# A change to a kernel

A Trainium2 kernel in raw Bass. Each change is traced through the code before it is run; then its result is given, and at the end why.

## The inputs

From the reference program:

~~~python
D_MODEL = 1024
BATCH = 1
SEQ = 256
DEPTH = 2
N_MEM = 256
D_MIX = D_MODEL
CONV_HEADS = 4
CONV_DIM = D_MIX // 4
CONV_WIDTH = 3
REC_HEADS = 4
REC_DIM = D_MIX // 2
REC_HEAD_DIM = REC_DIM // REC_HEADS
REC_EXPAND = 128
REC_FDIM = REC_HEADS * REC_EXPAND
CHUNK = 64
POOL_DIM = D_MIX - CONV_DIM - REC_DIM
POOL_WINDOWS = (2, 4, 8, 16)
POOL_GROUP = POOL_DIM // len(POOL_WINDOWS)
D_IN = 3 * CONV_DIM + 2 * REC_FDIM + 2 * REC_DIM + POOL_DIM
CA_HEADS = 4
CA_HEAD_DIM = D_MODEL // CA_HEADS
D_FF = 2816
ALPHA = (2.0 * DEPTH) ** 0.25
BETA = (8.0 * DEPTH) ** -0.25
LN_EPS = 1e-5
RMS_EPS = 1e-6
GRID_W = 64
CTX_LEN = 256
N_MIXERS = 2
N_HEADS = 8
N_KV_HEADS = 2
HEAD_DIM = D_MODEL // N_HEADS
KV_REP = N_HEADS // N_KV_HEADS
QKV_DIM = (N_HEADS + 2 * N_KV_HEADS) * HEAD_DIM
Q_BLOCK = 128
WINDOW = 128
ROPE_THETA = 10000.0
NEG_INF = -1e30
N_WINDOW_LAYERS = DEPTH // N_MIXERS
PEER_HEADS = 8
PEER_TOPK = 16
N_KEYS = 128
N_EXPERTS = N_KEYS * N_KEYS
PEER_QDIM = 256
def setup_inputs(seed=0):
    out = dict(first_inputs(seed))
    for name, value in second_inputs(seed + 1).items():
        if name != "x":
            out[name + "_2"] = value
    return out
def setup_inputs(seed=0):
    import zlib
    import numpy as np
    out = dict(_drawn_inputs(seed))
    spreads = {}
    factors = {'rec_norm_g': 8.0,
     'pool_scale': 7.025,
     'norm1_gain_2': 8.0,
     'norm2_gain_2': 4.326,
     'q_norm_gain_2': 8.0,
     'k_norm_gain_2': 8.0,
     'attn_sinks_2': 8.0}
    for name, (base, spread) in spreads.items():
        noise = np.random.default_rng([zlib.crc32(name.encode()), seed]).standard_normal(out[name].shape)
        drawn = base * np.exp(spread * noise) if base else spread * noise
        out[name] = __import__('jax').numpy.asarray(drawn.astype(out[name].dtype))
    for name, factor in factors.items():
        out[name] = (out[name] * factor).astype(out[name].dtype)
    return out
~~~

## The kernel

This version passes the check below. Parts that the changes do not touch are left out, as marked.

~~~python
from contextlib import ExitStack, contextmanager
import numpy as np
import concourse.bass as bass
from concourse import mybir
F32 = mybir.dt.float32
BF16 = mybir.dt.bfloat16
U32 = mybir.dt.uint32
U8 = mybir.dt.uint8
ALU = mybir.AluOpType
ACT = mybir.ActivationFunctionType
AX = mybir.AxisListType.X
P = 128
D = 1024
KT = D // P
T = 256
NB = T // P
L = 2
# ... lines 18 to 24 left out
CA_SCALE = 256.0 ** -0.5
HEADS = 8
GROUPS = 2
# ... lines 28 to 31 left out
PEER_H = 8
TOPK = 16
SLOTS = PEER_H * TOPK
LOWEST = -3.0e38
NEG = -1e30
# ... lines 37 to 52 left out
DIAGS = 3
N_PAIRS = NB * SLOTS
PEER_PARTS = ((0, 0, 2, (0,) * 15),
              (0, 2, 4, (0,) * 15),
              (0, 4, 8, (0, 0, 0, 0, 2) + (2,) * 5 + (1, 2, 2, 2, 1)),
              (1, 0, 8, (7,) * 5 + (5,) * 5 + (3, 5, 5, 5, 2)))
# ... lines 59 to 64 stand in the diff
EARLY_DOTS = 8
LEVEL_DOTS = 3
SEARCH_DOTS = (0, 0, 2, 2, 2, 2, 4, 4, 4, 4, 4, 4, 6, 5, 5, 5, 5, 5, 5, 6, 7, 3)
MORE_EARLY = FF_SLOTS - sum(SEARCH_DOTS)
LATE_DOTS = SLOTS - FF_SLOTS - EARLY_DOTS - 8 * LEVEL_DOTS
MIX_SUMS = 8, 16, 16
assert sum(MIX_SUMS) + FF_SLOTS == SLOTS
CONSTS = dict(ident=128, mean_d=128, rot=128, cos=256, sin=256, rcount=512, restart=256,
              iota=16)
FIRST = dict(ln_g=32, ln_b=32, conv_w=6, lb=4, omlb=4, norm_g=4, pool_scale=2, pool_w=256)
SECOND = dict(ada_b=L * 48, gain1=L * 8, gain2=L * 8, q_gain=L, k_gain=L, sinks=8, c=16)
# ... lines 76 to 82 left out
class Lane:
    def __init__(self, eng, refills=()):
        self.eng, self.refills, self.loops, self.count = eng, refills, [], {}
    def begin(self, name):
        return 0 if name in self.refills else AHEAD.get(name, 0)
    def now(self, sem, back=0):
        v = self.count.setdefault(sem.name, self.begin(sem.name)) - back
        for reg, per in self.loops:
            if per.get(sem.name):
                v = reg * per[sem.name] + v
        return v
    def skip(self, sem, by):
        self.count[sem.name] = self.count.get(sem.name, self.begin(sem.name)) + by
    def next(self, sem, by=1):
        self.skip(sem, by)
        return self.now(sem)
    def adds(self, sem, by=1):
        self.skip(sem, by)
        return by
# ... lines 102 to 112 left out
def program(nc, a, out):
    with ExitStack() as ctx:
        def sems(names):
            return [ctx.enter_context(nc.semaphore(n)) for n in names.split()]
        (consts_in, window_in, vecs_in, masks_in, x_in, mem_in, ctx_in, subk_in) = sems(
            "consts_in window_in vecs_in masks_in x_in mem_in ctx_in subk_in")
        (chunk_done, gate_done, up_done, down_done) = sems(
            "chunk_done gate_done up_done down_done")
        (silu_done, hidden_done, resid_done, mean_done, centred_done, square_done, var_done, std_done,
         scaled_done, h_done) = sems(
            "silu_done hidden_done resid_done mean_done centred_done square_done var_done std_done "
            "scaled_done h_done")
        (layer_vecs, lb_max, lb_exp, eps_set, zeros_set) = sems(
            "layer_vecs lb_max lb_exp eps_set zeros_set")
        (z_done, f_done, log_done, decay_done, exp_done, qk_done, level_done, level_taken, o_done,
         o_square_done, o_ms_done, o_std_done) = sems(
            "z_done f_done log_done decay_done exp_done qk_done level_done level_taken o_done o_square_done "
            "o_ms_done o_std_done")
        (pooled_sums, pool_mm_done, pooled_done, conv_done, rec_done) = sems(
            "pooled_sums pool_mm_done pooled_done conv_done rec_done")
        (cs_done, cmax_done, cexp_done, cprob_done, cpt_done, cpt_taken, co_done, co_taken) = sems(
            "cs_done cmax_done cexp_done cprob_done cpt_done cpt_taken co_done co_taken")
        (c_silu, c_rows_in, c_rows_silu, ada_used, ada_taken, ada_done, mods_done) = sems(
            "c_silu c_rows_in c_rows_silu ada_used ada_taken ada_done mods_done")
        (sq2_done, ms2_done, std2_done, norm2_done, mod2_done) = sems(
            "sq2_done ms2_done std2_done norm2_done mod2_done")
        (qkv_taken, qk_sq_done, qk_ms_done, qk_std_done, rot_done, rot_taken, roped) = sems(
            "qkv_taken qk_sq_done qk_ms_done qk_std_done rot_done rot_taken roped")
        (s_done, s_max, sink_exp, s_exp, s_prob, pt_done, pt_taken, pv_done, pv_taken, x_added) = sems(
            "s_done s_max sink_exp s_exp s_prob pt_done pt_taken pv_done pv_taken x_added")
        (tm_done, tm_taken, pq_taken, sc_done, sc_taken, top_ready, top_exp, idx_done) = sems(
# ... lines 144 to 151 stand in the diff
            "pool_pause dve_pause dve_step stored")
        weights_in = sems(" ".join(f"weights_{s}" for s in range(WR)))
        rows_in = sems(" ".join(f"rows_{s}" for s in range(GR)))
        pairs_in = sems(" ".join(f"pairs_{s}" for s in range(PAIRS)))
        ff_in = [sems(f"{part}_in_0 {part}_in_1") for part in ("gate", "up", "down")]
        ada_in = sems(" ".join(f"ada_in_{s}" for s in range(GR)))
        ff_done = [gate_done, up_done, down_done]
        def sb(name, cols, dt=F32):
            return ctx.enter_context(nc.sbuf_tensor(name, [P, cols], dt))
# ... lines 161 to 167 left out
        x_t = view(sb("x_t", KT * T), 0, KT, T)
        mem_tile = sb("mem_t", KT * T)
        mem_t = view(mem_tile, 0, KT, T)
        window = view(mem_tile, 0, NB, T)
# ... lines 172 to 178 left out
        keys_t = view(sb("keys_t", GROUPS * 2 * T), 0, GROUPS, 2 * T)
# ... lines 180 to 192 left out
        gains = view(sb("gains", L * 2 * 8 * 2), 0, L, 2, 8, 2)
# ... lines 194 to 198 left out
        wts = sb("wts", SLOTS)
# ... lines 200 to 205 left out
        eps = sb("eps", 2)
        cond = sb("cond", 2 * KT)
        std = sb("std", T)
# ... lines 209 to 211 left out
        def const(name, *dims):
            at, n = cc[name]
            return view(consts, at, *(dims or (n,)))
# ... lines 215 to 220 stand in the diff
        resid = view(arena, 0, KT, T)
        mix = view(arena, 0, KT, T)
        sq = view(arena, 2048, KT, T)
        z_f, z_q, z_g = (view(arena, 2048 + 1024 * i, REC_H, T) for i in range(3))
        z_h, z_c, z_b = (view(arena, 5120 + 512 * i, 2, T) for i in range(3))
        v_tm = view(arena, 6656, NB, 2, T)
# ... lines 227 to 230 left out
        ca_pt = view(arena, 9728, NB, CA_H, P)
        qk = [[view(arena, 10752 + 2048 * i + 1024 * j, 4, T) for j in range(2)] for i in range(2)]
        ca_k = view(arena, 10752, KT, T)
        ca_v = view(arena, 12800, CA_H, NB, T)
# ... lines 235 to 243 left out
        sq2 = view(arena, 0, KT, T)
# ... lines 245 to 247 left out
        h2 = view(arena, 2048, KT, T)
# ... lines 249 to 272 left out
        ps_a = ctx.enter_context(nc.psum_tensor("ps_a", [P, 2048], F32))
        ps_b = ctx.enter_context(nc.psum_tensor("ps_b", [P, 1024], F32))
        ps_c = ctx.enter_context(nc.psum_tensor("ps_c", [P, 512], F32))
# ... lines 276 to 279 left out
        def _(eng):
            sp = Lane(eng, ("chunk_done", "gate_done", "up_done", "down_done"))
# ... lines 282 to 284 left out
            def chunk_loads(src, at, n):
                def load(s, row):
                    eng.wait_ge(chunk_done, sp.next(chunk_done))
                    eng.dma_start(wring[:, s, :], row).then_inc(weights_in[s], sp.adds(weights_in[s], 16))
# ... lines 289 to 297 left out
            def ff_loads(tile, ft, part):
                eng.wait_ge(ff_done[part], sp.next(ff_done[part]))
# ... lines 300 to 316 left out
            eng.dma_start(x_t, a["x_t"]).then_inc(x_in, 16)
# ... lines 318 to 350 left out
            chunk_loads(a["second_w"], LAYER_1 + ADA_CHUNKS + 8, 4)
            eng.wait_ge(chunk_done, sp.now(chunk_done))
# ... lines 353 to 361 stand in the diff
            G = nc.gpsimd
            def pause():
                eng.sem_inc(pool_pause, 1)
            def gather(table, where, at=0, n=SLOTS):
# ... lines 366 to 396 left out
            for done in ff_done:
                eng.wait_ge(done, po.next(done, L * 2 * FT))
            for l in range(L):
                for n in range(N_PAIRS):
# ... lines 401 to 404 left out
                    if l or n >= PAIRS:
                        eng.wait_ge(pair_used, po.next(pair_used))
# ... lines 407 to 412 left out
        def _(eng):
            pe = Lane(eng)
            mm = nc.tensor.matmul
# ... lines 416 to 443 left out
            def mean_of(src, bank, weights, ready, n_ready):
                for k in range(KT):
                    if k % (KT // n_ready) == 0:
                        eng.wait_ge(ready, pe.next(ready))
                    ins = mm(bank, weights, src[:, k, :], start=k == 0, stop=k == KT - 1)
                return ins
            def ada(n):
                per = {f"weights_{s}": 32 for s in range(WR)}
                with pe.loop(n // (2 * WR), chunk_done=2 * WR, ada_taken=2, ada_done=1, **per) as i:
# ... lines 453 to 459 left out
                    for half in range(2):
                        eng.wait_ge(ada_taken, pe.next(ada_taken))
                        for q in range(4):
                            ins = mm(ps_d[:, bass.ds(i * 16 + half * 8 + 2 * q, 2)], ada_row[half][0:2, q * P:(q + 1) * P],
                                     ident[0:2, 0:2], start=True, stop=True)
                    ins.then_inc(ada_done, pe.adds(ada_done))
            def mod_row_part(bank, s0, s1):
                for s in range(s0, s1):
                    w = chunk(s)
                    for k in range(2):
                        ins = mm(ps_b[0:2, bank * 512:(bank + 1) * 512], cond[:, 4 * s + 2 * k:4 * s + 2 * k + 2],
                                 w[:, k * 512:(k + 1) * 512], start=s + k == 0, stop=(s, k) == (WR - 1, 1))
                    ins.then_inc(chunk_done, pe.adds(chunk_done))
                if s1 == WR:
# ... lines 474 to 481 stand in the diff
                def stats(n, g):
                    eng.wait_ge(qk_sq_done, pe.next(qk_sq_done))
                    if n >= 2:
                        eng.wait_ge(qk_std_done, pe.next(qk_std_done))
                    mm(ps_a[:, (g % 2) * 512:(g % 2 + 1) * 512], mean_d, view(arena, 9216 + 512 * g, 512),
                       start=True, stop=True).then_inc(qk_ms_done, pe.adds(qk_ms_done))
                    eng.wait_ge(qkv_taken, pe.next(qkv_taken))
                    if rope:
                        if n >= 2:
                            eng.wait_ge(rot_taken, pe.next(rot_taken))
                        mm(ps_a[:, 1024 + (g % 2) * 512:1024 + (g % 2 + 1) * 512], rot, view(arena, 4096 + 512 * g, 512),
                           start=True, stop=True).then_inc(rot_done, pe.adds(rot_done))
                for n, g in enumerate(groups):
                    if g == 1:
                        mod_row_free()
                    fm_group(2 * g, ps_b[:, (g % 2) * 512:(g % 2 + 1) * 512], h2, None if n else mod_ready)
                    if n:
                        stats(n - 1, groups[n - 1])
                tm_group(2, ps_b[:, 512:1024], h2)
                stats(len(groups) - 1, groups[-1])
                eng.wait_ge(qkv_taken, pe.next(qkv_taken))
                pe.skip(qk_std_done, min(len(groups), 2))
                pe.skip(rot_taken, 2 if rope else 0)
            def attention(blocks, windowed):
                n, units = len(blocks) * P, NB * GROUPS
                eng.wait_ge(roped, pe.next(roped))
                def unit_scores(u):
                    b, g = u // GROUPS, u % GROUPS
                    if u:
                        eng.wait_ge(s_exp, pe.next(s_exp))
                    for r in range(REP):
# ... lines 513 to 520 stand in the diff
                unit_scores(0)
                for u in range(units):
                    if u + 1 < units:
                        unit_scores(u + 1)
                    eng.wait_ge(s_prob, pe.next(s_prob))
                    for j in blocks:
                        if u or j >= 2:
                            eng.wait_ge(pt_taken, pe.next(pt_taken))
                        for r in range(REP):
                            ins = mm((ps_c, ps_d)[j % 2][:, r * P:(r + 1) * P], probs[u % 2][:, r, j * P:(j + 1) * P],
# ... lines 531 to 545 left out
            def peer_scores(l, rows=False):
# ... lines 547 to 549 left out
                for k in range(KT):
                    eng.wait_ge(mod2_done, pe.next(mod2_done))
                for b in range(NB):
                    for g in range(PQ_CHUNKS // WR):
# ... lines 554 to 564 left out
                        for t in range(WR):
                            w = chunk(t)
                            for k in range(KT):
                                ins = mm(ps_b[:, (g % 2) * 512 + t * P:(g % 2) * 512 + (t + 1) * P],
                                         w[:, k * P:(k + 1) * P], h2[:, k, b * P:(b + 1) * P],
# ... lines 570 to 574 left out
                    for j in range(2 * PEER_H):
                        ins = mm(ps_a[:, j * N_KEYS:(j + 1) * N_KEYS], pq_t[:, j, b * P:(b + 1) * P],
                                 subk[:, l, j % 2, :], start=True, stop=True)
                    ins.then_inc(sc_done, pe.adds(sc_done))
                eng.wait_ge(sc_taken, pe.next(sc_taken))
            def weighted_sums(l):
# ... lines 581 to 586 stand in the diff
                    elif n == CTX_STATS:
                        eng.wait_ge(qk_sq_done, pe.next(qk_sq_done))
                        mm(ps_d[:, :], mean_d, view(arena, 9216 + 512 * 4, 512), start=True, stop=True).then_inc(
                            qk_ms_done, pe.adds(qk_ms_done))
                        eng.wait_ge(qkv_taken, pe.next(qkv_taken, 2))
                        pe.skip(qk_std_done, 1)
                for n in range(N_PAIRS):
                    b = n // SLOTS
                    if n % SLOTS == 0:
                        for j in range(2):
                            mm(ps_a[:, b * D + j * 512:b * D + (j + 1) * 512], zeros[:, 0:P], zeros[:, :], start=True,
                               stop=False, skip_group_check=True)
                    at = l * N_PAIRS + n
                    eng.wait_ge(diag_done, pe.next(diag_done))
                    for k in range(KT):
# ... lines 602 to 607 stand in the diff
            def finish():
                eng.wait_ge(pout_done, pe.next(pout_done, NB))
                for k in range(KT):
                    for b in range(NB):
                        ins = nc.tensor.transpose(acc_t[:, k, b * P:(b + 1) * P], h_tm[:, b, k * P:(k + 1) * P], ident)
# ... lines 613 to 620 left out
            rms()
# ... lines 622 to 633 left out
            def feed_forward(h_ready):
                for j in range(4):
                    mm(ps_a[:, j * 512:(j + 1) * 512], zeros[:, 0:P], zeros[:, :], start=True, stop=False,
                       skip_group_check=True)
# ... lines 638 to 666 left out
            def layer_norm():
                mean_of(resid, ps_c[:, 0:T], mean_d, resid_done, 4).then_inc(mean_done, pe.adds(mean_done))
                mod_row_part(1, 0, 1)
                mean_of(sq, ps_d[:, 0:T], mean_d, square_done, 4).then_inc(var_done, pe.adds(var_done))
# ... lines 671 to 676 left out
            for l in range(L):
# ... lines 678 to 690 left out
                def level(i):
# ... lines 692 to 695 left out
                    for b in range(NB if i < 8 else 1):
                        for h in range(REC_H):
                            ks = slice(b * P, (b + 1) * P)
# ... lines 699 to 749 left out
                for b in range(NB):
                    eng.wait_ge(cprob_done, pe.next(cprob_done))
                    for m in range(NB):
                        for h in range(CA_H):
                            ins = nc.tensor.transpose((ps_c, ps_d)[m][:, h * P:(h + 1) * P],
                                                      ca_e[b][:, h, m * P:(m + 1) * P], ident)
# ... lines 756 to 759 left out
                    for h in range(CA_H):
                        for c in range(2):
                            for m in range(NB):
                                ins = mm(ps_b[:, (2 * h + c) * P:(2 * h + c + 1) * P],
# ... lines 764 to 768 left out
                layer_norm()
                feed_forward(h_take)
# ... lines 771 to 777 stand in the diff
                    nc.tensor.transpose(ps_d[:, 0:2 * ADA_CHUNKS], mod_tm[0:2 * ADA_CHUNKS, :],
                                        ident[0:2 * ADA_CHUNKS, 0:2 * ADA_CHUNKS]).then_inc(ada_done, pe.adds(ada_done))
                    eng.wait_ge(x_final, pe.next(x_final, KT))
                qkv([0, 1, 2, 3, 4], True)
                eng.wait_ge(mods_done, 2 * L)
# ... lines 783 to 790 left out
        @block.scalar
        def _(eng):
# ... lines 793 to 819 stand in the diff
                    eng.wait_ge(mod_row_out[i % 2], ac.now(mod_row_out[i % 2]))
                if i >= CTX_MOD_ROWS:
# ... lines 822 to 827 left out
            def qkv(l, groups, first_block, deviations=True):
                def deviation(g):
                    eng.wait_ge(qk_ms_done, ac.next(qk_ms_done))
                    act(view(arena, 9216 + 512 * g, 512), ps_a[:, (g % 2) * 512:(g % 2 + 1) * 512], ACT.Sqrt,
                        scale=D / P, bias=eps[:, 1:2]).then_inc(qk_std_done, ac.adds(qk_std_done))
                for n, g in enumerate(groups):
# ... lines 834 to 836 left out
                    act(view(arena, 9216 + 512 * g, 512), bank, ACT.Square).then_inc(qk_sq_done, ac.adds(qk_sq_done))
                    act(view(arena, 4096 + 512 * g, 512), bank, ACT.Copy, scale=gain).then_inc(
# ... lines 839 to 846 left out
            def attention(blocks, sink):
                n, units = len(blocks) * P, NB * GROUPS
                def exps(u):
# ... lines 850 to 852 left out
                    for r in range(REP):
                        ins = act(probs[u % 2][:, r, 0:n], ps_a[:, r * 512:r * 512 + n], ACT.Exp, scale=SCALE,
                                  bias=stats[:, 4 + r:5 + r], accum_out=stats[:, 8 + r:9 + r])
                    ins.then_inc(s_exp, ac.adds(s_exp))
                exps(0)
                for u in range(units):
# ... lines 859 to 861 left out
                    for j in blocks:
                        eng.wait_ge(pt_done, ac.next(pt_done))
                        act(pt[:, j, :], (ps_c, ps_d)[j % 2][:, :], ACT.Copy).then_inc(pt_taken, ac.adds(pt_taken))
# ... lines 865 to 896 left out
            def weighted_sums(l):
                def gelus(n0, n1):
                    for n in range(n0, n1):
                        eng.wait_ge(dot_done, ac.next(dot_done))
                        act(wts[:, n % SLOTS:n % SLOTS + 1], dots[:, n % SLOTS:n % SLOTS + 1],
                            ACT.Gelu_apprx_tanh).then_inc(slot_gelu, ac.adds(slot_gelu))
                        if l == 0:
                            ctx_piece(n)
                def ctx_piece(n):
                    if n == CTX_RMS:
                        eng.wait_ge(x_final, ac.now(x_final))
                        squares(ctx_t)
                    elif n == CTX_STD:
                        deviation()
                    elif n == CTX_MOD:
# ... lines 912 to 917 stand in the diff
                            bias=eps[:, 1:2]).then_inc(qk_std_done, ac.adds(qk_std_done))
                at = 0
# ... lines 920 to 924 left out
                gelus(at, N_PAIRS)
# ... lines 926 to 968 left out
            def layer_norm(n):
                for j in range(4):
                    eng.wait_ge(centred_done, ac.next(centred_done))
                    act(
                        sq[:, 2 * j:2 * j + 2, :], resid[:, 2 * j:2 * j + 2, :], ACT.Square).then_inc(
                            square_done, ac.adds(square_done))
                eng.wait_ge(var_done, ac.next(var_done))
                act(std[:, :], ps_d[:, 0:T], ACT.Sqrt, bias=eps[:, 0:1]).then_inc(std_done, ac.adds(std_done))
                for k in range(KT):
                    if k % 2 == 0:
                        eng.wait_ge(scaled_done, ac.next(scaled_done))
                    act(x_t[:, k, :], resid[:, k, :], ACT.Identity, scale=vec(cur, fc, "ln_g", n * KT + k),
                                         bias=vec(cur, fc, "ln_b", n * KT + k)).then_inc(h_done, ac.adds(h_done))
            for l in range(L):
# ... lines 983 to 1017 left out
                for j in range(2):
                    act(view(arena, 8704 + 512 * j, 512), ps_a[:, 1024 + 512 * j:1536 + 512 * j],
                                                ACT.Square).then_inc(o_square_done, ac.adds(o_square_done))
                group(14, ca_v[:, 2])
                eng.wait_ge(o_ms_done, ac.next(o_ms_done))
                act(view(arena, 9728, 1024), ps_a[:, 0:1024], ACT.Sqrt, scale=D / P,
                                          bias=eps[:, 1:2]).then_inc(o_std_done, ac.adds(o_std_done))
# ... lines 1025 to 1037 left out
                for b in range(NB):
                    eng.wait_ge(cmax_done, ac.next(cmax_done))
                    for h in range(CA_H):
                        ins = act(ca_e[b][:, h, :], ps_a[:, b * 1024 + h * T:b * 1024 + (h + 1) * T], ACT.Exp,
                                  scale=CA_SCALE, bias=stats[:, 24 + 4 * b + h:25 + 4 * b + h],
                                  accum_out=stats[:, 32 + 4 * b + h:33 + 4 * b + h])
                    ins.then_inc(cexp_done, ac.adds(cexp_done))
                for b in range(NB):
                    if b:
                        eng.wait_ge(co_done, ac.now(co_done))
                    for m in range(NB):
                        eng.wait_ge(cpt_done, ac.next(cpt_done))
                        act(ca_pt[:, m, :, :], (ps_c, ps_d)[m][:, :], ACT.Copy).then_inc(cpt_taken, ac.adds(cpt_taken))
# ... lines 1051 to 1055 left out
                ac.skip(chunk_done, KT)
# ... lines 1057 to 1061 left out
            for l in range(L):
                if l == 0:
                    eng.wait_ge(h_done, ac.now(h_done))
                    rms(x_t, 0, 0, 0)
                    eng.wait_ge(mod_row_out[1], ac.now(mod_row_out[1]))
# ... lines 1067 to 1073 stand in the diff
                weighted_sums(l)
        @block.vector
        def _(eng):
            ve = Lane(eng, ("down_done",))
            V = nc.vector
            def bcast(ap, *shape):
                return ap.to_broadcast([P, *shape])
            def modulation(l, part, product):
                at = sc_["ada_b"][0] + ADA_CHUNKS * l + 24 * part
                V.tensor_tensor(mods[:, l, 24 * part:24 * part + 24], product, bcast(second[:, at:at + 24].unsqueeze(2), 24, 2),
# ... lines 1084 to 1086 left out
                V.scalar_tensor_tensor(gains[:, l, part], mods[:, l, 24 * part + 8:24 * part + 16, :], 1.0,
                                       bcast(second[:, at:at + 8].unsqueeze(2), 8, 2), ALU.add, ALU.mult).then_inc(
# ... lines 1089 to 1091 left out
            def ada_tiles(n):
                for j in range(tiles_done[0], min(tiles_done[0] + n, FIRST_ADA)):
# ... lines 1094 to 1098 left out
                        if c == 0:
                            ins.then_inc(dve_step, ve.adds(dve_step))
                    eng.wait_ge(dve_step, ve.now(dve_step))
# ... lines 1102 to 1114 stand in the diff
                    raw, r = qk_raw[:, 2 * g:2 * g + 2, :], qk_r[:, 2 * g:2 * g + 2, :]
                    out = qk_n[:, 2 * g:2 * g + 2, :] if g < 4 else keys_t[:, :, key_at:key_at + T]
                    eng.wait_ge(qkv_taken, ve.next(qkv_taken))
                    ada_tiles(tiles)
                    eng.wait_ge(qk_std_done, ve.next(qk_std_done))
                    V.reciprocal(r, r).then_inc(dve_step, ve.adds(dve_step))
                    if rope:
                        eng.wait_ge(rot_done, ve.next(rot_done))
                        V.tensor_tensor(raw, raw, bcast(cos.unsqueeze(1), 2, T), ALU.mult).then_inc(
                            dve_step, ve.adds(dve_step))
                        V.tensor_tensor(out, view(ps_a, 1024 + (g % 2) * 512, 2, T), bcast(sin.unsqueeze(1), 2, T),
# ... lines 1126 to 1136 left out
            def attention(blocks, windowed, tiles=0):
                n = len(blocks) * P
                for u in range(NB * GROUPS):
# ... lines 1140 to 1162 left out
                    V.reciprocal(stats[:, 20:24], stats[:, 8:12]).then_inc(dve_step, ve.adds(dve_step))
# ... lines 1164 to 1166 left out
                    V.tensor_tensor(over_sum[u % 2], bcast(ident.unsqueeze(1), REP, P),
                                    bcast(stats[:, 20:24].unsqueeze(2), REP, P), ALU.mult).then_inc(
                        s_prob, ve.adds(s_prob))
                ve.skip(pt_done, 2 * len(blocks))
            def gated_add(x, ps, l, part, who, added, ready=None):
                for k in range(KT):
                    if ready is not None and k % 2 == 0:
                        eng.wait_ge(ready, ve.next(ready, 2))
                    V.scalar_tensor_tensor(x[:, k, :], ps[:, k, :], mods[:, l, 24 * part + 16 + k, who:who + 1],
                                           x[:, k, :], ALU.mult, ALU.add).then_inc(added, ve.adds(added))
            def best_step(step, values, left, top, at):
                if step == 2:
                    return V.match_replace(left, top[:, 0:8], values, LOWEST)
                src, best = (values, slice(0, 8)) if step < 2 else (left, slice(8, 16))
# ... lines 1181 to 1196 left out
            def expert_ids(l, b, part, h0=0, h1=PEER_H, split=False):
# ... lines 1198 to 1202 left out
                if part == 0:
# ... lines 1204 to 1212 left out
                    for c in range(2):
                        V.tensor_copy(place[c][:, s0:s1], pos_u[:, (1 + c) * SLOTS + s0:(1 + c) * SLOTS + s1]).then_inc(
# ... lines 1215 to 1255 left out
            def gate_experts(b, h0=0, h1=PEER_H):
# ... lines 1257 to 1261 left out
                V.reciprocal(over, total).then_inc(dve_step, ve.adds(dve_step))
# ... lines 1263 to 1312 left out
                V.tensor_tensor(wts[:, :], wts[:, :], gate, ALU.mult).then_inc(dve_step, ve.adds(dve_step))
                eng.wait_ge(dve_step, ve.now(dve_step))
# ... lines 1315 to 1320 stand in the diff
                                               x_final, ve.adds(x_final))
            def weighted_sums(l):
                def dot(n):
                    at = l * N_PAIRS + n
                    arrived = pairs_in[at % PAIRS]
                    eng.wait_ge(arrived, ve.next(arrived, 16))
                    if at >= 2:
                        eng.wait_ge(dot_done, ve.now(dot_done, 1))
                    V.scalar_tensor_tensor(products[n % 2], pairs[:, at % PAIRS, 0, :], 1.0, h_tm[:, n // SLOTS, :],
                                           ALU.mult, ALU.mult, accum_out=dots[:, n % SLOTS:n % SLOTS + 1]).then_inc(
                                               dot_done, ve.adds(dot_done))
                def diag(n):
                    at, s = l * N_PAIRS + n, n % SLOTS
                    eng.wait_ge(slot_gelu, ve.next(slot_gelu))
                    if at >= DIAGS:
                        eng.wait_ge(pair_used, ve.next(pair_used))
                    V.tensor_scalar(diags[:, at % DIAGS, :], ident, wts[:, s:s + 1], gates[:, n // SLOTS, s:s + 1],
                                    ALU.mult, ALU.mult).then_inc(diag_done, ve.adds(diag_done))
# ... lines 1339 to 1346 stand in the diff
                            ve.skip(chunk_done, 4)
                            qk_norm([4], False, 0)
                        if n == ADD_FIRST:
                            eng.wait_ge(pair_used, ve.now(pair_used, -(DIAGS - (ADD_FIRST - SLOTS))))
                            gated_add_block(l, 0)
                at = 0
                for p, (b, h0, h1, after) in enumerate(PEER_PARTS):
# ... lines 1354 to 1372 left out
                        at += after[10 + part]
                    if p >= EARLY_PARTS:
# ... lines 1375 to 1382 stand in the diff
            eng.wait_ge(dve_step, ve.now(dve_step))
            V.memset(eps[:, 1:2], RMS_EPS).then_inc(eps_set, ve.adds(eps_set))
# ... lines 1385 to 1389 left out
            raw = [vec(first, fc, "lb", l * n_first, 4) for l in range(L)]
# ... lines 1391 to 1398 left out
            V.reciprocal(lbs[:, 20:24], lbs[:, 16:20]).then_inc(dve_step, ve.adds(dve_step))
# ... lines 1400 to 1501 left out
            def layer_norm(wait=0):
# ... lines 1503 to 1510 left out
                for j in range(4):
                    V.tensor_tensor(
                        resid[:, 2 * j:2 * j + 2, :], resid[:, 2 * j:2 * j + 2, :],
                        bcast(ps_c[:, 0:T].unsqueeze(1), 2, T), ALU.subtract).then_inc(
                            centred_done, ve.adds(centred_done))
                eng.wait_ge(std_done, ve.next(std_done))
                V.reciprocal(std[:, :], std[:, :]).then_inc(dve_step, ve.adds(dve_step))
                eng.wait_ge(dve_step, ve.now(dve_step))
                eng.wait_ge(centred_done, ve.now(centred_done))
                for j in range(4):
                    V.tensor_tensor(
                        resid[:, 2 * j:2 * j + 2, :], resid[:, 2 * j:2 * j + 2, :],
                        bcast(std[:, :].unsqueeze(1), 2, T), ALU.mult).then_inc(scaled_done, ve.adds(scaled_done))
            for l in range(L):
# ... lines 1525 to 1557 left out
                def decays(i):
                    if i == 8:
# ... lines 1560 to 1566 left out
                        V.tensor_tensor(
                            d[:, :, 0, :], bcast(both, *full), b[:, :, 0, :], ALU.subtract).then_inc(
                                dve_step, ve.adds(dve_step))
                        V.tensor_tensor(
                            d[:, :, 1, :], bcast(end[1], *full), b[:, :, 1, :], ALU.subtract).then_inc(
# ... lines 1572 to 1637 left out
                src, n = pool_u, 1
                for g, dst in enumerate((pool_s[0], pool_s[1], pool_s[0], pool_s[1])):
# ... lines 1640 to 1645 left out
                    src, n = dst, 2 * n
# ... lines 1647 to 1651 left out
                V.reciprocal(r, r).then_inc(dve_step, ve.adds(dve_step))
                eng.wait_ge(dve_step, ve.now(dve_step))
                V.tensor_tensor(dec[0], view(ps_a, 1024, REC_H, T), r, ALU.mult).then_inc(dve_step, ve.adds(dve_step))
# ... lines 1655 to 1673 left out
                for b in range(NB):
                    eng.wait_ge(cs_done, ve.next(cs_done))
                    mx, neg = stats[:, 48 + 4 * b:52 + 4 * b], stats[:, 24 + 4 * b:28 + 4 * b]
                    V.tensor_reduce(
                        mx, view(ps_a, b * 1024, CA_H, T), AX, ALU.max).then_inc(dve_step, ve.adds(dve_step))
                    eng.wait_ge(dve_step, ve.now(dve_step))
                    V.tensor_scalar(neg, mx, -CA_SCALE, None, ALU.mult).then_inc(cmax_done, ve.adds(cmax_done))
                for b in range(NB):
                    eng.wait_ge(cexp_done, ve.next(cexp_done))
                    rs = stats[:, 32 + 4 * b:36 + 4 * b]
                    V.reciprocal(stats[:, 48 + 4 * b:52 + 4 * b], rs).then_inc(dve_step, ve.adds(dve_step))
                    eng.wait_ge(dve_step, ve.now(dve_step))
                    V.tensor_tensor(
                        ca_e[b], ca_e[b], bcast(stats[:, 48 + 4 * b:52 + 4 * b].unsqueeze(2), CA_H, T),
# ... lines 1688 to 1690 left out
                ve.skip(chunk_done, WR)
                feed_forward(h_ctx, True)
                layer_norm()
                ve.skip(chunk_done, WR)
# ... lines 1695 to 1701 stand in the diff
                    eng.wait_ge(ada_done, ve.next(ada_done))
                    by_who = ps_d[:, 0:2 * ADA_CHUNKS].rearrange("p (w j) -> p j w", w=2)
                    for part in range(2):
                        modulation(1, part, by_who[:, 24 * part:24 * part + 24, :])
                ve.skip(chunk_done, QKV_CHUNKS)
                qk_norm(range(5), True, T)
                attention([0, 1, 2, 3], l == 1)
                project_out(x_t, l, 0)
                eng.wait_ge(x_added, ve.now(x_added))
                rms(x_t)
                ve.skip(chunk_done, NB * PQ_CHUNKS)
                weighted_sums(l)
                eng.wait_ge(x_final, ve.now(x_final))
def shape_constants():
# ... lines 1716 to 1734 left out
    window = np.where(np.abs(q - t[None, None, :]) <= 128, 0.0, NEG).astype(np.float32)
# ... lines 1736 to 1742 left out
def laid_out(x):
# ... lines 1744 to 1753 left out
    def act(v):
        return v.T.reshape(KT, P, T).transpose(1, 0, 2)
# ... lines 1756 to 1784 left out
    consts, masks, window = shape_constants()
    return dict(consts=consts, masks=masks, window=window, vecs1=np.concatenate(vecs1, 1),
                vecs2=np.concatenate([parts[n].reshape(P, -1) for n in SECOND], 1),
                x_t=act(x["x"][0]), mem_t=act(x["mem"][0]), ctx_t=act(x["ctx_2"][0]), ffn=np.concatenate(ffn),
# ... lines 1789 to 1807 left out
~~~

## The check

Each version is built for the chip and then run in the instruction-level simulator with its race detector on. The run must end, and the outputs must be finite and agree with the reference within bounds. A version can fail by a data race, a semaphore race, a deadlock, NaN or inf, wrong values, a read of memory that it has not written, or a refusal by the build. The simulator fills memory that was never written with NaN and refuses most reads of bytes that still belong to an earlier tile.

## Change 1, to the kernel above

~~~diff
--- before.py
+++ after.py
@@ -59,6 +59,7 @@
 EARLY_PARTS = 2
 CTX_RMS, CTX_MEAN, CTX_STD, CTX_NORM, CTX_MOD = (SLOTS + s for s in (12, 16, 20, 24, 26))
 CTX_QKV, CTX_TAKE, CTX_STATS, CTX_DEV, CTX_KEYS = (SLOTS + s for s in (30, 34, 38, 42, 46))
+X_RMS, X_MEAN, X_STD, X_NORM, X_MOD = (SLOTS + s for s in (56, 60, 64, 68, 72))
 ADD_FIRST = SLOTS + 6
 HEAD_SLOTS = GR
 FF_SLOTS = HEAD_SLOTS + TURN_SLOTS * FT_TURNS
@@ -144,8 +145,8 @@
             "tm_done tm_taken pq_taken sc_done sc_taken top_ready top_exp idx_done")
         (idx_now_done, row_used, dots_done, gelu_done, pout_done, po_tm_done, x_final) = sems(
             "idx_now_done row_used dots_done gelu_done pout_done po_tm_done x_final")
-        (pair_used, dot_done, slot_gelu, diag_done, block_done) = sems(
-            "pair_used dot_done slot_gelu diag_done block_done")
+        (pair_used, dot_done, slot_gelu, diag_done, tail_done) = sems(
+            "pair_used dot_done slot_gelu diag_done tail_done")
         (mod_row_taken, mod_tm_in) = sems("mod_row_taken mod_tm_in")
         mod_row_out = sems("mod_row_out_0 mod_row_out_1")
         (pool_pause, dve_pause, dve_step, stored) = sems(
@@ -215,6 +216,7 @@
         ident, mean_d, rot = const("ident"), const("mean_d"), const("rot")
         cos, sin, restart, iota = const("cos"), const("sin"), const("restart"), const("iota")
         rcount = const("rcount", 2, T)
+        ALL, FIRST_BLOCK, LAST_BLOCK = slice(0, T), slice(0, P), slice(P, T)
         def vec(tile, where, name, i=0, n=1):
             at = where[name][0] + i
             return tile[:, at:at + n]
@@ -353,9 +355,13 @@
             eng.dma_start(window, a["window"]).then_inc(window_in, 16)
             chunk_loads(a["second_w"], LAYER_1 + ADA_CHUNKS, SECOND_CHUNKS)
             chunk_loads(a["second_w"], LAYER_1 + ADA_CHUNKS + PQ_AT, PQ_CHUNKS)
-            eng.wait_ge(x_final, sp.next(x_final, KT + L * NB * KT))
-            eng.dma_start(out, x_t).then_inc(stored, 16)
-            eng.wait_ge(stored, 16)
+            eng.wait_ge(x_final, sp.next(x_final, KT + (L * NB - 1) * KT))
+            eng.dma_start(out[:, :, FIRST_BLOCK], x_t[:, :, FIRST_BLOCK]).then_inc(stored, 16)
+            for k in range(0, KT, KT // 2):
+                ks = slice(k, k + KT // 2)
+                eng.wait_ge(x_final, sp.next(x_final, KT // 2))
+                eng.dma_start(out[:, ks, LAST_BLOCK], x_t[:, ks, LAST_BLOCK]).then_inc(stored, 16)
+            eng.wait_ge(stored, 48)
         @block.gpsimd
         def _(eng):
             po = Lane(eng, ("row_used",))
@@ -474,8 +480,8 @@
                     pe.skip(mod_row_taken, 1)
             def mod_row_free():
                 eng.wait_ge(mod_row_taken, pe.now(mod_row_taken))
-            def rms():
-                mean_of(sq2, ps_c[:, 0:T], mean_d, sq2_done, 4).then_inc(ms2_done, pe.adds(ms2_done))
+            def rms(cols=ALL):
+                mean_of(sq2[:, :, cols], ps_c[:, cols], mean_d, sq2_done, 4).then_inc(ms2_done, pe.adds(ms2_done))
             def mod_ready(k):
                 eng.wait_ge(mod2_done, pe.next(mod2_done))
             def qkv(groups, rope):
@@ -513,8 +519,11 @@
                         q = qk_n[:, REP * g + r, b * P:(b + 1) * P]
                         if windowed:
                             mm(ps_a[:, r * 512:r * 512 + T], q, keys_t[:, g, 0:T], start=True, stop=True)
-                            mm(ps_a[:, r * 512 + T:r * 512 + 2 * T], q, keys_t[:, g, T:2 * T], start=True, stop=False)
-                            ins = mm(ps_a[:, r * 512 + T:r * 512 + 2 * T], ident, window[:, b, :], start=False, stop=True)
+                            mm(ps_a[:, r * 512 + T:r * 512 + 2 * T], q, keys_t[:, g, T:2 * T], start=True, stop=False,
+                               skip_group_check=True)
+                            far = (1 - b) * P
+                            ins = mm(ps_a[:, r * 512 + T + far:r * 512 + T + far + P], ident, window[:, b, far:far + P],
+                                     start=False, stop=True, skip_group_check=True)
                         else:
                             ins = mm(ps_a[:, r * 512:r * 512 + n], q, keys_t[:, g, 0:n], start=True, stop=True)
                     ins.then_inc(s_done, pe.adds(s_done))
@@ -581,6 +590,9 @@
                 def ctx_piece(n):
                     if n == CTX_MEAN:
                         rms()
+                    elif n == X_MEAN:
+                        rms(FIRST_BLOCK)
+                        pe.skip(mod2_done, KT)
                     elif n == CTX_QKV:
                         fm_group(8, ps_b[:, 0:512], h2, mod_ready)
                         tm_group(2, ps_b[:, 512:1024], h2)
@@ -602,6 +614,8 @@
                         ins = mm(ps_a[:, b * D + k * P:b * D + (k + 1) * P], pairs[:, at % PAIRS, 1, k * P:(k + 1) * P],
                                  diags[:, at % DIAGS, :], start=False, stop=n % SLOTS == SLOTS - 1,
                                  skip_group_check=True)
+                        if n == N_PAIRS - 1 and k == KT // 2 - 1:
+                            ins.then_inc(tail_done, pe.adds(tail_done))
                     ins.then_inc(pair_used, pe.adds(pair_used))
                     if l == 0:
                         ctx_piece(n)
@@ -771,7 +785,7 @@
                 layer_norm()
                 pe.skip(h_done, KT)
             for l in range(L):
-                rms()
+                rms(LAST_BLOCK if l else ALL)
                 if l == 0:
                     finish()
                     eng.wait_ge(mod_tm_in, 16)
@@ -793,27 +807,27 @@
             ac = Lane(eng)
             def act(out, in_, func, **k):
                 return nc.scalar.activation(out, in_, func, **k)
-            def squares(src, ready=None):
+            def squares(src, ready=None, cols=ALL):
                 for j in range(4):
                     if ready is not None:
                         eng.wait_ge(ready, ac.next(ready, 2))
                     act(
-                        sq2[:, 2 * j:2 * j + 2, :], src[:, 2 * j:2 * j + 2, :], ACT.Square).then_inc(
+                        sq2[:, 2 * j:2 * j + 2, cols], src[:, 2 * j:2 * j + 2, cols], ACT.Square).then_inc(
                             sq2_done, ac.adds(sq2_done))
-            def deviation():
+            def deviation(cols=ALL):
                 eng.wait_ge(ms2_done, ac.next(ms2_done))
-                act(std[:, :], ps_c[:, 0:T], ACT.Sqrt, bias=eps[:, 1:2]).then_inc(std2_done, ac.adds(std2_done))
-            def modulate(l, part, who):
+                act(std[:, cols], ps_c[:, cols], ACT.Sqrt, bias=eps[:, 1:2]).then_inc(std2_done, ac.adds(std2_done))
+            def modulate(l, part, who, cols=ALL):
                 for k in range(KT):
                     if k % 2 == 0:
                         eng.wait_ge(norm2_done, ac.next(norm2_done))
-                    act(h2[:, k, :], h2[:, k, :], ACT.Identity, scale=gains[:, l, part, k, who:who + 1],
+                    act(h2[:, k, cols], h2[:, k, cols], ACT.Identity, scale=gains[:, l, part, k, who:who + 1],
                                             bias=mods[:, l, 24 * part + k, who:who + 1]).then_inc(
                                                 mod2_done, ac.adds(mod2_done))
-            def rms(src, l, part, who, ready=None):
-                squares(src, ready)
-                deviation()
-                modulate(l, part, who)
+            def rms(src, l, part, who, ready=None, cols=ALL):
+                squares(src, ready, cols)
+                deviation(cols)
+                modulate(l, part, who, cols)
             def mod_row_take(i, bank, row):
                 eng.wait_ge(chunk_done, ac.next(chunk_done, WR))
                 if i >= 2:
@@ -912,6 +926,13 @@
                         modulate(1, 0, 1)
                     elif n == CTX_TAKE:
                         qkv(1, [4], 0, False)
+                    elif n == X_RMS:
+                        eng.wait_ge(x_final, ac.now(x_final, -KT))
+                        squares(x_t, cols=FIRST_BLOCK)
+                    elif n == X_STD:
+                        deviation(FIRST_BLOCK)
+                    elif n == X_MOD:
+                        modulate(1, 0, 0, FIRST_BLOCK)
                     elif n == CTX_DEV:
                         eng.wait_ge(qk_ms_done, ac.next(qk_ms_done))
                         act(view(arena, 9216 + 512 * 4, 512), ps_d[:, :], ACT.Sqrt, scale=D / P,
@@ -1067,7 +1088,7 @@
                     ac.skip(x_final, KT)
                 else:
                     ac.skip(x_final, KT)
-                    rms(x_t, l, 0, 0, x_final)
+                    rms(x_t, l, 0, 0, x_final, LAST_BLOCK)
                 qkv(l, range(5), 2)
                 attention([0, 1, 2, 3], l == 1)
                 peer_scores(x_t, l, 0, PEER_PARTS[:EARLY_PARTS])
@@ -1102,13 +1123,14 @@
                     ins.then_inc(ada_used, ve.adds(ada_used))
                     eng.wait_ge(ada_used, ve.now(ada_used))
                     tiles_done[0] += 1
-            def rms(src):
+            def rms(src, cols=ALL):
+                n = cols.stop - cols.start
                 eng.wait_ge(std2_done, ve.next(std2_done))
-                V.reciprocal(std[:, :], std[:, :]).then_inc(dve_step, ve.adds(dve_step))
+                V.reciprocal(std[:, cols], std[:, cols]).then_inc(dve_step, ve.adds(dve_step))
                 eng.wait_ge(dve_step, ve.now(dve_step))
                 for j in range(4):
-                    V.tensor_tensor(h2[:, 2 * j:2 * j + 2, :], src[:, 2 * j:2 * j + 2, :],
-                                                         bcast(std[:, :].unsqueeze(1), 2, T), ALU.mult).then_inc(
+                    V.tensor_tensor(h2[:, 2 * j:2 * j + 2, cols], src[:, 2 * j:2 * j + 2, cols],
+                                                         bcast(std[:, cols].unsqueeze(1), 2, n), ALU.mult).then_inc(
                                                              norm2_done, ve.adds(norm2_done))
             def qk_norm(groups, rope, key_at, tiles=0):
                 for g in groups:
@@ -1315,6 +1337,11 @@
             per_turn = dict(row_used=TURN_SLOTS, dve_step=1, **{f"rows_{s}": 16 * TURN_SLOTS // GR for s in range(GR)})
             def gated_add_block(l, b):
                 for k in range(KT):
+                    if b and k % (KT // 2) == 0:
+                        if k == 0:
+                            eng.wait_ge(tail_done, ve.next(tail_done))
+                        else:
+                            eng.wait_ge(pair_used, ve.now(pair_used, -DIAGS))
                     tokens = x_t[:, k, b * P:(b + 1) * P]
                     V.scalar_tensor_tensor(tokens, ps_a[:, b * D + k * P:b * D + (k + 1) * P],
                                            mods[:, l, 40 + k, 0:1], tokens, ALU.mult, ALU.add).then_inc(
@@ -1339,8 +1366,12 @@
                 def slots(n0, n1):
                     for n in range(n0, n1):
                         dot(n)
-                        if n:
+                        if n and n < N_PAIRS - 1:
                             diag(n - 1)
+                        if n >= N_PAIRS - 2:
+                            diag(n)
+                        if l == 0 and n == X_NORM:
+                            rms(x_t, FIRST_BLOCK)
                         if l == 0 and n == CTX_NORM:
                             rms(ctx_t)
                         if l == 0 and n == CTX_KEYS:
@@ -1375,8 +1406,6 @@
                         gate_experts(b, h0, h1)
                         eng.wait_ge(dve_step, ve.now(dve_step))
                 slots(at, N_PAIRS)
-                diag(N_PAIRS - 1)
-                eng.wait_ge(pair_used, ve.now(pair_used, -DIAGS))
                 gated_add_block(l, 1)
             V.memset(zeros[:, :], 0.0).then_inc(zeros_set, ve.adds(zeros_set))
             V.memset(eps[:, 0:1], LN_EPS).then_inc(dve_step, ve.adds(dve_step))
@@ -1695,7 +1724,7 @@
                 ve.skip(h_done, 4 * KT)
             eng.wait_ge(h_done, ve.now(h_done))
             for l in range(L):
-                rms(x_t)
+                rms(x_t, LAST_BLOCK if l else ALL)
                 if l == 0:
                     eng.wait_ge(po_tm_done, ve.next(po_tm_done))
                     gated_add(ctx_t, acc_t, 0, 1, 1, x_final)
~~~

### Trace

1. Hunks in order.
- Five slots: X_RMS 184, X_MEAN 188, X_STD 192, X_NORM 196, X_MOD 200.
- `block_done` becomes `tail_done`.
- Slices ALL 0:256, FIRST_BLOCK 0:128, LAST_BLOCK 128:256.
- SP: one final store becomes three, `stored` waited at 48.
- PE `rms(cols)` on `sq2`, `ps_c`.
- Window mask added to 128 columns instead of 256, with group checks skipped.
- PE `ctx_piece`: rms of the first block plus a skip of `mod2_done`.
- PE: `tail_done` at pair 255, k = 3.
- Layer 1 norm takes LAST_BLOCK only, on PE, ACT and Vector.
- ACT helpers gain `cols`, and X pieces are added.
- Vector `rms(cols)`.
- `gated_add_block` waits inside for b = 1.
- `slots` reorders the last diags and adds `rms(x_t, FIRST_BLOCK)`.

2. Does the final store read finished data? `x_final` gets 8 from the context add, then 8 per block: 16, 24, 32, 40. SP first waits 8 + 3*8 = 32, which is block 0 of layer 1. Then it waits 36 (k 0..3 of block 1) and 40. Vector writes the other half or the other columns meanwhile, so bytes are disjoint. Three DMAs add 48 and only the total is waited, which the Trainium skill ("DMA: Bandwidth & Descriptors") allows as full completion. Both sides keep the same [128, k, 128] shape.

3. Is the mask still complete? `window` is 0 where |q - t| <= 128. For b = 0, t in 0..127 differs by at most 127, so that half is zero; `far` = 128 covers the rest. For b = 1, `far` = 0 and t in 128..255 is the zero half. The matmul into columns 256..511 has `start=True`, which sets the bits there; the masked add has `start=False` inside it, so it accumulates. The earlier columns 0..255 lose their bits but keep data and are not added to again. The near half never gets `stop=True`. The Trainium skill ("PSUM — Partial Sum Buffer") says last_mm has no observable effect, and both open-group matmuls carry `skip_group_check=True`. The next unit starts with an ordinary `start=True` matmul in that bank; no printed line makes this a refusal, though the group check's bookkeeping is not visible.

4. Do the last diags all run? For n = 253: diag(252). For n = 254: dot(254), diag(253), diag(254). For n = 255: the first condition is false, then diag(255). Each runs once, in order. diag(254) waits for gelu 254, which needs only dot(254), already issued. It also waits `pair_used` for pair at - 3, whose diag is already issued. No cycle.

5. Can Vector read `ps_a` too early or in a bank that PE writes? For b = 1, k 0..3 is columns 1024..1535, bank 2; k 4..7 is 1536..2047, bank 3. `tail_done` rides on the k = 3 matmul of pair 255, and matmuls complete in program order (TensorE page), so bank 2 is final and PE is only in bank 3. At k = 4 the wait is `ve.now(pair_used, -DIAGS)`: layer 0 made 253 waits, plus 3 gives 256; layer 1 gives 509 + 3 = 512. `tail_done` is waited at 1 and 2. Block 0 takes neither wait and keeps its own at ADD_FIRST.

6. Is the early read of `x_t` on ACT ordered? The ACT count is 8 after the skip in layer 0, and `now(x_final, -KT)` is 16, which is block 0 added by Vector at n = 134. Layer 1 skips 8 to 16, then waits 18, 20, 22, 24: block 1 of layer 0. Block 1 writes touch columns 128..255, so they do not meet ACT or Vector reads of 0..127. Vector's own later read of `x_t` comes after `std2_done`, which follows that ACT wait.

7. Who still uses `sq2`, `ps_c`, `std`? The context mean read `sq2` at 144 and ACT waited `ms2_done` at 148 before overwriting at 184. PE rewrites `ps_c` at 188 after `sq2_done` from ACT, which is queued after the ACT read at 148. Vector read `std` at 152, and ACT waited `norm2_done` at 154 before writing at 192. Layer 1 writes `ps_c[:, 128:256]` only after new `sq2_done`, behind the ACT read at 192.

8. Does writing `h2` at 196 hit PE reads of the context norm at 158? PE reads it in `fm_group(8)` and `tm_group(2)`. ACT takes both at 162, and its deviation at 170 raises `qk_std_done`, on which Vector's `qk_norm([4], ...)` waits at 174. Vector is therefore behind both reads. The ACT modulation at 200 waits `norm2_done`.

9. Does the first half of `h2` survive until layer 1? It sits in arena 2048..4095. The peer part counts add to 20 and 80, so selection is done by about slot 100. The pair ring and `h_tm` ran beside the full context `h2` already. Remaining left-out arena views give no writer in the printed lines. Layer 1 writes only columns 128..255 before `qkv`.

10. Counts on `mod2_done`: PE consumes 8 for the context at 158, skips 8 at 188, and layer 1's eight waits come after both. The k-th wait implies the second block of tile k, with the first block earlier in ACT order. `gains[:, 1, 0, k, 0:1]` comes from `modulation`, which writes both who columns in one operation, needed already at 154. The others pair: `sq2_done` 4 and 4, `ms2_done` 1, `std2_done` 1, `norm2_done` 4.

11. Could the X pieces deadlock? ACT at 184 needs Vector's 134. PE at 188 needs ACT's 184. ACT at 192 needs PE's 188, which needs diag 188, issued by Vector at 189. Vector at 196 needs ACT's 192, which needs dot 192. ACT at 200 needs dots through 200 and Vector's 196. All point backwards. The context pieces' spacing is the same four slots.

12. Weighing: the riskiest new access is Vector's read of `ps_a` bank 2 during PE's last four matmuls, closed by `ins.then_inc(tail_done, ...)` at k = 3. The remaining doubts are the unclosed group under `skip_group_check` and unprinted uses of the old semaphore name. The forecast is a pass.

Verdict before the run: it passes the check (chance of passing: 87 in 100).

### Result

The version passed the check. It also gave the right result on a Trainium2 chip.

## Why change 1 passed

A near version failed with a data race:

~~~text
PsumBankConflict: PSUM bank conflict (core 0): DVE READ(ps_a) and the earlier PE WRITE(ps_a) both use PSUM bank 2, partitions 0-31, and nothing orders them: the earlier instruction is PE instruction #6985 and engine DVE is only synchronized with PE instructions through #6983.
Prior Instruction I-10336 :  PE Matmult out=[dt.float32@ps_a_set+1408:[[2048, 128], [1, 128]]] in=[dt.float32@arena_set+11904:[[19044, 128], [1, 128]], dt.float32@ring_set+7552:[[14336, 128], [1, 128]]] start_tensor_calc=False stop_tensor_calc=True tile_size=(128, 128) tile_position=(0, 0)  update:S[tail_done]++1
[cut]
~~~

From that version to this one:

~~~diff
--- before.py
+++ after.py
@@ -615,5 +615,5 @@
                                  diags[:, at % DIAGS, :], start=False, stop=n % SLOTS == SLOTS - 1,
                                  skip_group_check=True)
-                        if n == N_PAIRS - 1 and k % 2 and k < KT - 1:
+                        if n == N_PAIRS - 1 and k == KT // 2 - 1:
                             ins.then_inc(tail_done, pe.adds(tail_done))
                     ins.then_inc(pair_used, pe.adds(pair_used))
@@ -1338,6 +1338,6 @@
             def gated_add_block(l, b):
                 for k in range(KT):
-                    if b and k % 2 == 0:
-                        if k < KT - 2:
+                    if b and k % (KT // 2) == 0:
+                        if k == 0:
                             eng.wait_ge(tail_done, ve.next(tail_done))
                         else:
~~~

The tightest place is the layer's last block sum. Vector reads `ps_a[:, b * D + k * P:...]` while PE still runs pair 255's eight matmuls. For b = 1, k 0..3 are columns 1024..1535 (bank 2) and k 4..7 are 1536..2047 (bank 3). `if n == N_PAIRS - 1 and k == KT // 2 - 1` puts `tail_done` on the k = 3 matmul, the last one in bank 2. Vector waits for it at k = 0. At k = 4, `ve.now(pair_used, -DIAGS)` gives 256, then 512, so bank 3 is finished too.

The near version incremented at k = 1, 3, 5 and waited at k = 0, 2, 4. Its message names bank 2 and a PE write at `ps_a_set+1408`: 1024 + 3*128, hence k = 3. Vector was ordered only through #6983, two instructions before #6985, hence k = 1. The columns were disjoint, but half a bank was released while PE wrote the other half.

The rule is in the message and in the PSUM skill page: two engines may not use one bank and quadrant unordered, even at different addresses. The chip passed this version; the near version on a chip is not run.

The trace in hindsight. Step 5 decided it, with the bank boundary at k = 4 and counts 256 and 512, which recount correctly. Step 11 is false where it says "The context pieces' spacing is the same four slots": 140, 144, 148 and 152 are four apart, but `CTX_MOD` is 154, two after `CTX_NORM`. Its dependency argument does not need that.

Step 9 rests on left-out arena views. Step 8's "ACT takes both at 162" rests partly on left-out lines, though PE issues the statistics matmul after both groups.

The pass settles the group bookkeeping of step 3 in the simulator, the unprinted uses of `block_done`, and, for this run, the arena doubt. The chip's right result supports the mask change there.

To carry over. When an evacuation starts before a matmul sequence ends, map each semaphore increment to its last PSUM column and check that it closes a whole 2 KiB bank before another engine reads any part of that bank.
